# A change to a kernel

A Trainium2 kernel in raw Bass. Each change is traced through the code before it is run; then its result is given, and at the end why.

## The inputs

From the reference program:

~~~python
D_MODEL = 1024
BATCH = 1
SEQ = 256
DEPTH = 2
HEAD_DIM = 64
HEADS_PER_GROUP = 8
DILATION_GROUPS = ((128, 1), (512, 4), (2048, 16))
N_GROUPS = len(DILATION_GROUPS)
ATTN_WIDTH = N_GROUPS * HEADS_PER_GROUP * HEAD_DIM
ATTN_OUT_WIDTH = HEADS_PER_GROUP * HEAD_DIM
CONV_CH = D_MODEL
CONV_WIDTH = 31
D_FF = ((8 * D_MODEL // 3 + 255) // 256) * 256
IN_WIDTH = 3 * ATTN_WIDTH + 2 * CONV_CH + 2 * D_MODEL
ROPE_THETA = 10000.0
Q_BLOCK = 128
EPS = 1e-6
NEG = -1e30
RNN_WIDTH = 1024
RNN_BLOCKS = 16
RNN_CONV = 4
LRU_C = 8.0
NSA_HEADS = 16
NSA_KV_HEADS = 4
GQA_REP = NSA_HEADS // NSA_KV_HEADS
CMP_BLOCK = 32
CMP_STRIDE = 16
CMP_HIDDEN = 128
SLC_BLOCK = 64
SLC_TOPK = 4
WINDOW = 256
Q_CHUNK = 64
FORCE_BONUS = 1.0e4
ROPE_THETA_2 = 500000.0
ROPE_DIM = HEAD_DIM // 4
SC_WIDTH = D_MODEL
SC_CONV = 3
D_FF_2 = 2816
FFN_CONV = 3
NEG_2 = -1e30
AB_SPLITS = (RNN_WIDTH, RNN_WIDTH, NSA_HEADS * HEAD_DIM) + (NSA_KV_HEADS * HEAD_DIM,) * 6 + (3 * NSA_HEADS,)
def setup_inputs(seed=0):
    out = dict(first_inputs(seed))
    for name, value in second_inputs(seed + 1).items():
        if name != "x":
            out[name + "_2"] = value
    return out
def setup_inputs(seed=0):
    import zlib
    import numpy as np
    out = dict(_drawn_inputs(seed))
    spreads = {}
    factors = {'ffn1_norm': 2.679,
     'mix_norm': 3.199,
     'q_norm': 8.0,
     'k_norm': 8.0,
     'conv_ln_g': 2.694,
     'ffn2_norm': 3.201,
     'norm_ffn_post_2': 3.105,
     'lru_b_r_2': 8.0,
     'lru_b_i_2': 8.0,
     'cmp_pe_k_2': 45.493,
     'cmp_pe_v_2': 8.0,
     'sc_conv_b_2': 6.031,
     'ffn_conv_b_2': 3.492}
    for name, (base, spread) in spreads.items():
        noise = np.random.default_rng([zlib.crc32(name.encode()), seed]).standard_normal(out[name].shape)
        drawn = base * np.exp(spread * noise) if base else spread * noise
        out[name] = __import__('jax').numpy.asarray(drawn.astype(out[name].dtype))
    for name, factor in factors.items():
        out[name] = (out[name] * factor).astype(out[name].dtype)
    return out
~~~

## The kernel

This version passes the check below. Parts that the changes do not touch are left out, as marked.

~~~python
import math
from contextlib import ExitStack
import numpy as np
import concourse.bass as bass
from concourse import mybir
ALU = mybir.AluOpType
ACT = mybir.ActivationFunctionType
F32 = mybir.dt.float32
F32R = mybir.dt.float32r
X_AXIS = mybir.AxisListType.X
P = 128
D_MODEL = 1024
SEQ = 256
DEPTH = 2
KT = D_MODEL // P
TT = SEQ // P
D_FF = 2816
FT = D_FF // P
HD = 64
# ... lines 20 to 27 left out
NSA_HEADS = 16
NSA_KV = 4
NSA_REP = NSA_HEADS // NSA_KV
NSA_TILES = NSA_HEADS * HD // P
RNN_TAPS = 4
SHORT_TAPS = 3
CMP_BLOCK = 32
CMP_STRIDE = 16
N_CMP = (SEQ - CMP_BLOCK) // CMP_STRIDE + 1
HALF_BLOCK = CMP_STRIDE // 2
CMP_ROOM = 32
# ... lines 39 to 49 stand in the diff
        self.count, self.now, self.per, self.before = {}, None, {}, {}
    def next(self, sem, k=1):
        self.count[sem.name] = n = self.count.get(sem.name, 0) + k
        return n if self.now is None else self.now * self.per[sem.name] + n
    def last(self, sem):
        return self.count[sem.name]
    def skip(self, sem, k):
        self.count[sem.name] = self.count.get(sem.name, 0) + k
    def turn(self, i, per):
        self.now, self.per = i, {sem.name: k for sem, k in per}
        self.before = {name: self.count.get(name, 0) for name in self.per}
    def turned(self, number):
        for name, k in self.per.items():
            asked = self.count.get(name, 0) - self.before[name]
            assert asked == k, (name, asked, k)
            self.count[name] = self.before[name] + k * number
        self.now = None
def vector_columns():
    at, n = {}, 0
# ... lines 69 to 80 left out
        at[name, 0] = n
# ... lines 82 to 85 left out
for _name, _width in (("mean_all", P), ("one", 1), ("eps", 1),
                      ("identity", P), ("mean_head", P), ("rot", P), ("rot16", P),
                      ("dup0", P), ("dup1", P), ("rotdup0", P), ("rotdup1", P),
# ... lines 89 to 95 stand in the diff
def residue_order():
    return np.arange(SEQ).reshape(SEQ // 4, 2, 2).transpose(1, 0, 2).reshape(-1)
def shape_tables():
    t = {}
    eye = np.eye(P, dtype=np.float64)
    t["identity"] = eye
# ... lines 102 to 113 left out
    for par in range(2):
        pick = np.zeros((2, 1))
        pick[par] = 1.0
# ... lines 117 to 131 left out
    for q in range(TT):
        i = order[q * P:(q + 1) * P][:, None]
        own = order[q * P:(q + 1) * P][None, :]
        blocks = []
        for (window, dil), keys in zip(((128, 1), (512, 4), (2048, 16)), (order[None, :], own, own)):
            ok = ((i - keys) % dil == 0) & (np.abs(i - keys) // dil <= window // (2 * dil))
            blocks.append(np.where(ok, 0.0, NEG))
        t[f"mask{q}"] = np.concatenate(blocks, 1)
        i = q * P + np.arange(P)[:, None]
        t[f"causal{q}"] = np.where(np.arange((q + 1) * P)[None, :] <= i, 0.0, NEG)
        end = np.arange(N_CMP)[None, :] * CMP_STRIDE + CMP_BLOCK - 1
# ... lines 143 to 149 stand in the diff
def build(nc, x_in, weights, vecs_in, tables_in, bv_in, mod_in, out):
    with ExitStack() as ctx:
        def sb(name, *shape, dt=F32):
            return ctx.enter_context(nc.sbuf_tensor(name, [P, *shape], dt))
        def sem(name):
            return ctx.enter_context(nc.semaphore(name))
# ... lines 156 to 165 left out
        tabs = sb("tabs", N_TAB)
        gate_a = sb("gate_a", 2, SEQ)
        hid_hi_all = sb("hid_hi", NSA_KV * (2 * HALF_BLOCK + P), dt=F32R)
        hid_lo_all = sb("hid_lo", NSA_KV * (2 * HALF_BLOCK + P), dt=F32R)
        hid_hi = hid_hi_all[:, 0:2 * SEQ].rearrange("p (a b) -> p a b", a=2)
        hid_lo = hid_lo_all[:, 0:2 * SEQ].rearrange("p (a b) -> p a b", a=2)
# ... lines 172 to 181 stand in the diff
        rsum = sb("rsum", 2 * TT * NSA_HEADS)
        rrec = sb("rrec", 2 * TT * NSA_HEADS)
        ARENA = 20750
        arena = sb("arena", ARENA)
# ... lines 186 to 197 left out
        conv = take(KT, SEQ)
# ... lines 199 to 222 left out
        th = take(KT, SEQ)
        hk = take(NSA_KV * N_CMP)
# ... lines 225 to 231 stand in the diff
        s2 = kcs_row[:, 0:1024].rearrange("p (a b) -> p a b", a=2)
# ... lines 233 to 236 left out
        pt2 = mod_w_row[:, 0:1024].rearrange("p (a b) -> p a b", a=2)
# ... lines 238 to 246 left out
        bank = [ctx.enter_context(nc.psum_tensor(f"bank{i}", [P, 512], F32)) for i in range(8)]
# ... lines 248 to 252 left out
        def tab(name):
            at, width = TABLES[name]
            return tabs[:, at:at + width]
        def vec(name, l, k=0, width=1):
            at = VEC[name, l] + k
            return vecs[:, at:at + width]
        def rows(ap, n):
            return ap[:, None, :].broadcast_to([P, n, ap.shape[-1]])
        def cols(ap, n):
            return ap[:, :, None].broadcast_to([P, ap.shape[1], n])
# ... lines 263 to 273 left out
        hi_ready = sem("weight_high_parts_ready")
        lo_ready = [sem(f"weight_low_part_ready{i}") for i in range(SPLIT)]
# ... lines 276 to 278 left out
        dve_link = sem("dve_result_written")
# ... lines 280 to 289 left out
        gate_ready = sem("activated_gate_ready")
        gate_copied = sem("gate_tile_copied")
        gate_convolved = sem("gate_tile_convolved")
        hid_ready = sem("hidden_tile_ready")
# ... lines 294 to 298 left out
        hm_root = sem("head_root_ready")
# ... lines 300 to 306 stand in the diff
        conv_ready = sem("convolution_ready")
# ... lines 308 to 340 left out
        decay_ready = sem("decay_ready")
# ... lines 342 to 349 stand in the diff
        kcs_ready = sem("doubled_kv_ready")
# ... lines 351 to 381 left out
        def _(sp):
# ... lines 383 to 391 left out
            with sp.Fori(1, whole) as i:
                for n in range(RAW):
                    sp.wait_ge(lo_ready[n % SPLIT], i * (RAW // SPLIT) + (n // SPLIT + 1 - RAW // SPLIT))
                    tile = weights[bass.ds(i * RAW + n, 1)].rearrange("a p w -> (a p) w")
                    sp.dma_start(w_raw[:, n, :], tile).then_inc(w_full[n], 16)
            for n in range(whole * RAW, N_TILES):
                sp.wait_ge(lo_ready[n % SPLIT], (n - RAW) // SPLIT + 1)
# ... lines 399 to 403 left out
        def _(pool):
            for n in range(DEPTH * MOD_PARTS * KT):
                if n >= MOD_BUF:
                    pool.wait_ge(mod_w_used, n - MOD_BUF + 1)
                pool.dma_start(mod_w[:, n % MOD_BUF, :], mod_in[n]).then_inc(mod_w_full[n % MOD_BUF], 16)
        @block.tensor
        def _(pe):
# ... lines 411 to 414 left out
            def mm(o, lhs, rhs, start=True, stop=True, sig=None, share=False):
                ins = pe.matmul(o, lhs, rhs, start=start, stop=stop, skip_group_check=share)
                if sig is not None:
                    ins.then_inc(sig, 1)
                elif state["release"]:
                    ins.then_inc(w_used, 1)
                    state["release"] = False
                return ins
            def slot():
                n = state["tile"] % SPLIT
                pe.wait_ge(lo_ready[n], w.next(lo_ready[n]))
# ... lines 426 to 466 left out
            def column_pair(each=None, frees="pair", order=range(KT), between=None):
                b = pair_bank(frees)
                if each is h_ready:
                    normed_pair(b)
                    return
                column(half(b, 0), each, order=order)
                if between is not None:
                    between()
                column(half(b, 1), sig=pair_full, order=order)
# ... lines 476 to 480 left out
            def ffn(mod=False):
                def down(j, par, last=False):
                    n = slot()
                    pe.wait_ge(hid_ready, w.next(hid_ready))
                    for m in range(KT):
                        product(half(m // 2, m % 2), n, m, hid_hi[:, par, :], hid_lo[:, par, :],
# ... lines 487 to 508 stand in the diff
                mm(o, h_lo[:, kt, tok], w_hi[:, n, at], False, False, share=True)
                mm(o, h_hi[:, kt, tok], w_lo[:, n, at], False, last, sig, share=True)
# ... lines 511 to 530 left out
            def turn(o, src, sig=None):
                ins = pe.transpose(o, src, tab("identity"))
                if sig is not None:
                    ins.then_inc(sig, 1)
            def first_mixer(l):
                if l == 0:
# ... lines 537 to 546 stand in the diff
                    owed[k] = None
# ... lines 548 to 555 left out
                def spread_roots(i):
# ... lines 557 to 559 left out
                    for c in range(2):
                        for qt in range(TT):
                            for par in range(2):
                                at = (c * TT + qt) * 2 + par
                                mm(bank[6][par * HD:(par + 1) * HD, (c * TT + qt) * P:(c * TT + qt + 1) * P],
                                   head_roots[:, i % 2, at:at + 1].broadcast_to([P, HD]), tab("identity"),
                                   sig=spread_full if (c, qt, par) == (1, TT - 1, 1) else None)
                for i in range(QT):
# ... lines 568 to 578 stand in the diff
                        spread_roots(QT - 2)
# ... lines 580 to 589 stand in the diff
                    hd, qt = u // TT, u % TT
# ... lines 591 to 599 left out
                def turns(u):
# ... lines 601 to 624 left out
                column_pair()
                pe.wait_ge(ytm_ready, w.next(ytm_ready))
                for qt in range(TT):
# ... lines 628 to 640 stand in the diff
                    n = slot()
# ... lines 642 to 646 left out
                    if i == 1:
                        pe.wait_ge(csq_ready, w.next(csq_ready))
# ... lines 649 to 692 stand in the diff
                        mm(half(2 * kind + g // 2, g % 2), tab(f"dup{g % 2}"),
                           zk[:, kind, (g // 2) * SEQ:(g // 2 + 1) * SEQ],
                           sig=kdup_full if g == NSA_KV - 1 else None)
                column_pair()
                column_pair()
                def q_rotated(i):
                    if i >= 2:
                        pe.wait_ge(qrot_free, w.next(qrot_free))
                    mm(bank[6 + i % 2][:, :], tab("rot16"), qn[:, 2 * i:2 * i + 2, :].rearrange("p a b -> p (a b)"),
                       sig=qrot_full)
                def k_rotated(kind):
                    for g in range(NSA_KV):
                        src = zk[:, kind, (g // 2) * SEQ:(g // 2 + 1) * SEQ]
                        mm(half(g // 2, g % 2), tab(f"dup{g % 2}"), src)
                        mm(half(2 + g // 2, g % 2), tab(f"rotdup{g % 2}"), src,
                           sig=kr_full if g == NSA_KV - 1 else None)
# ... lines 709 to 760 left out
                for qt in range(TT):
                    for par in range(2):
                        for k in range(NSA_HEADS // 2):
                            hd = 2 * k + par
                            g, p0 = hd // NSA_REP, HD * par
                            mm(bank[par][:, k * CMP_ROOM:k * CMP_ROOM + N_CMP], q_half(qn, hd, qt),
                               kcmp[p0:p0 + HD, g * N_CMP:(g + 1) * N_CMP],
                               sig=cs_full if (par, k) == (1, NSA_HEADS // 2 - 1) else None)
# ... lines 769 to 789 left out
                def turns(u):
# ... lines 791 to 833 left out
            def short_conv_mixer():
                for m in range(KT):
                    column_pair(h_ready if m == 0 else None)
                for i in range(KT // 2):
                    column_pair(None, vc_sum)
                for i in range(KT // 2):
# ... lines 840 to 857 stand in the diff
                mean_squares()
# ... lines 859 to 865 stand in the diff
            w = Count()
# ... lines 867 to 873 stand in the diff
                while state["split"] <= min(upto, N_TILES - 1):
                    n = state["split"]
# ... lines 876 to 878 left out
                    act_f(w_hi[:, n % SPLIT, :], w_raw[:, n % RAW, :], ACT.Copy).then_inc(hi_ready, 1)
# ... lines 880 to 890 left out
            def squares(src, ready):
                for kt in range(KT):
                    if kt % 2 == 0 and ready is not None:
                        act.wait_ge(ready, w.next(ready))
                    act_f(work[:, kt, :], src[:, kt, :], ACT.Square).then_inc(sq_ready, 1)
                act.wait_ge(stat_full, w.next(stat_full))
                act_f(rinv[:, :], half(6, 0), ACT.Sqrt, bias=tab("eps")).then_inc(root_ready, 1)
            def norm(ready, shift):
                squares(x, ready)
                for kt in range(KT):
                    act.wait_ge(scaled, w.next(scaled))
                    act_f(h_hi[:, kt, :], work[:, kt, :], ACT.Identity,
                          bias=shift[:, kt:kt + 1] if shift is not None else 0.0).then_inc(h_high, 1)
# ... lines 904 to 908 left out
            def ffn_steps(step):
                t0 = state["tile"]
                high_parts(t0 + 2)
                with act.Fori(0, FT // 2 - 1) as i:
                    w.turn(i, [(pair_full, 2), (gate_convolved, 2 * (step is conv_step)), (w_used, 6)]
                           + [(s, 16) for s in w_full])
                    for j in range(2):
                        step(j, t0 + 3 * j)
                        high_parts(t0 + 3 * j + 5)
                w.turned(FT // 2 - 1)
                state["split"] += 3 * (FT - 4)
                for j in range(FT - 2, FT):
                    step(j % 2, t0 + 3 * j)
                    high_parts(min(t0 + 3 * j + 5, t0 + 3 * FT + 1))
                state["tile"], state["pair"] = t0 + 3 * FT, state["pair"] + FT
            def plain_step(par, t):
                act.wait_ge(pair_full, w.next(pair_full))
                act_f(gate_a[:, par, :], half(UP + par, 0), ACT.Silu).then_inc(gate_ready, 1)
            def conv_step(par, t):
                act.wait_ge(pair_full, w.next(pair_full))
                act_f(fpad[:, par, SHORT_TAPS - 1:], half(UP + par, 0), ACT.Copy).then_inc(gate_copied, 1)
                high_parts(t + 3)
                act.wait_ge(gate_convolved, w.next(gate_convolved))
                act_f(gate_a[:, par, :], gate_a[:, par, :], ACT.Silu).then_inc(gate_ready, 1)
            def heads(count, maxima, per, exponentials, turned, n_turned, beside):
                for u in range(count + 1):
# ... lines 935 to 937 left out
                    if u >= 1:
                        act.wait_ge(pt_full, w.next(pt_full))
                        n = n_turned(u - 1)
                        act_f(turned[:, (u - 1) % 2, 0:n], bank[2 + (u - 1) % 2][:, 0:n], ACT.Copy).then_inc(pt_ready, 1)
                    beside(u)
            def first_mixer(l):
# ... lines 944 to 946 left out
                for m in range(KT):
                    b, _ = next_pair()
                    act_f(gate_a[:, m % 2, :], half(b, 1), ACT.Sigmoid,
                          bias=vec("b_in", l, KT + m)).then_inc(gate_ready, 1)
                    high_parts(state["tile"] + 2)
                def head_root(i):
                    act.wait_ge(hm_full, w.next(hm_full))
                    act_f(head_roots[:, i % 2, :], bank[2][:, 4 * TT * (i % 2):4 * TT * (i % 2 + 1)], ACT.Sqrt,
                          bias=tab("eps")).then_inc(hm_root, 1)
# ... lines 956 to 1033 left out
            def recurrent_nsa_mixer():
# ... lines 1035 to 1107 left out
                for kind, o, ready in ((0, hk, hk_ready), (1, hv, hv_ready)):
                    at = kind * SEQ + NSA_KV
                    src = bank[3][:, at:at + NSA_KV * N_CMP].rearrange("p (n g) -> p g n", g=NSA_KV)
# ... lines 1111 to 1149 left out
            def short_conv_mixer():
                for m in range(KT):
                    b, _ = next_pair()
                    act_f(gate_a[:, m % 2, :], half(b, 0), ACT.Copy).then_inc(gate_copied, 1)
# ... lines 1154 to 1177 left out
            for l in range(DEPTH):
                act.wait_ge(mod_ready, w.next(mod_ready, MOD_PARTS))
# ... lines 1180 to 1183 left out
                ffn_steps(conv_step)
                squares(y, y_down)
# ... lines 1186 to 1192 stand in the diff
                v.scalar_tensor_tensor(tiny[:, 0, :], lam, -1.0, lam, ALU.mult, ALU.max).then_inc(lam_ready, 1)
                v.tensor_scalar(tiny[:, 5, :], lam, -1.0, 0.0, ALU.mult, ALU.max).then_inc(dve_link, 1)
# ... lines 1195 to 1216 left out
                v.memset(fpad[:, :, 0:SHORT_TAPS - 1], 0.0).then_inc(dve_link, 1)
                dve.wait_ge(dve_link, w.next(dve_link))
            def low_parts(upto):
                while state["split"] <= min(upto, N_TILES - 1):
                    n = state["split"]
                    dve.wait_ge(hi_ready, w.next(hi_ready))
                    v.tensor_tensor(w_lo[:, n % SPLIT, :], w_raw[:, n % RAW, :],
                                    w_hi[:, n % SPLIT, :].bitcast(F32), ALU.subtract
                                    ).then_inc(lo_ready[n % SPLIT], 1)
                    state["split"] += 1
# ... lines 1227 to 1284 left out
            def hidden(par):
                g, b = gate_a[:, par, :], UP + par
                dve.wait_ge(gate_ready, w.next(gate_ready))
                v.tensor_tensor(hid_hi[:, par, :], g, half(b, 1), ALU.mult)
                v.tensor_tensor(g, g, half(b, 1), ALU.mult).then_inc(dve_link, 1)
                dve.wait_ge(dve_link, w.next(dve_link))
                v.tensor_tensor(hid_lo[:, par, :], g, hid_hi[:, par, :].bitcast(F32), ALU.subtract
                                ).then_inc(hid_ready, 1)
            def gate_conv(par, j, at_w, at_b):
                dve.wait_ge(gate_copied, w.next(gate_copied))
                g = gate_a[:, par, :]
                for k in range(SHORT_TAPS):
                    src = fpad[:, par, k:k + SEQ]
                    tap = vecs[:, bass.ds(j * SHORT_TAPS + (at_w + k), 1)]
                    if k == 0:
                        ins = v.tensor_scalar(g, src, tap, vecs[:, bass.ds(j + at_b, 1)], ALU.mult, ALU.add)
                    else:
                        ins = v.scalar_tensor_tensor(g, src, tap, g, ALU.mult, ALU.add)
                    if k < SHORT_TAPS - 1:
# ... lines 1304 to 1335 stand in the diff
                for b in range(4):
                    dve.wait_ge(down_full, w.next(down_full))
                    if l is None:
                        v.scalar_tensor_tensor(x[:, 2 * b:2 * b + 2, :], two(bank[b][:, :]), 0.5,
                                               x[:, 2 * b:2 * b + 2, :], ALU.mult, ALU.add).then_inc(x_ready, 1)
                    else:
                        v.tensor_copy(y[:, 2 * b:2 * b + 2, :], two(bank[b][:, :])).then_inc(y_down, 1)
# ... lines 1343 to 1361 left out
            def first_mixer(l):
# ... lines 1363 to 1372 left out
                for m in range(KT):
                    b, free = next_pair(wait=False)
                    dve.wait_ge(gate_ready, w.next(gate_ready))
                    tokens = upad[:, m, CONV_PAD:CONV_PAD + SEQ].rearrange("p (a h l) -> p h a l", h=2, l=2)
                    for r in range(2):
                        at = slice(r * P, (r + 1) * P)
                        ins = v.scalar_tensor_tensor(
                            tokens[:, r], half(b, 0)[:, at].rearrange("p (a l) -> p a l", l=2), vec("b_in", l, m),
                            gate_a[:, m % 2, at].rearrange("p (a l) -> p a l", l=2), ALU.add, ALU.mult)
                    ins.then_inc(free, 1)
# ... lines 1383 to 1391 stand in the diff
                def q_or_k(i):
                    gain, g = "q" if i < QT // 2 else "k", (2 * i % QT) // GT
                    z, t2, root = z_buf[:, i % 2, :], sq_buf[:, i % 2, :], head_roots[:, i % 2, :]
# ... lines 1395 to 1398 left out
                    low_parts(state["tile"] + 2)
                    dve.wait_ge(rot_full, w.next(rot_full))
                    v.scalar_tensor_tensor(two(t2), two(bank[7][:, :]), vec(gain + "_gain_swapped", l, g),
                                           rows(tab("sin"), 2), ALU.mult, ALU.mult).then_inc(rot_free, 1)
# ... lines 1403 to 1412 stand in the diff
                w.skip(pair_full, QT)
                state["pair"] += QT
                advance()
                for i in range(QT):
# ... lines 1417 to 1426 stand in the diff
                    v.tensor_tensor(vt[:, :, i * SEQ:(i + 1) * SEQ], two(bank[b][:, :]),
                                    rows(v_bias[:, i * SEQ:(i + 1) * SEQ], TT), ALU.add).then_inc(free, 1)
                    some_taps(TAPS_V - TAPS_V // 2)
                    low_parts(state["tile"] + 2)
# ... lines 1431 to 1439 stand in the diff
                    v.tensor_tensor_reduce(scores_s[:, u % 2, :], bank[u % 2][:, :], tab(f"mask{qt}"), -SCALE, -4.0 * NEG,
# ... lines 1441 to 1476 left out
                for i in range(KT // 2):
# ... lines 1478 to 1480 left out
                    if i == 1:
# ... lines 1482 to 1485 left out
                        for kt in list(range(GT, KT)) + list(range(GT)):
                            v.tensor_tensor(conv[:, kt, :], conv[:, kt, :], rinv[:, :], ALU.mult).then_inc(cnorm, 1)
                        for kt in range(GT, KT):
# ... lines 1489 to 1495 stand in the diff
                    for c in range(2):
                        m = 2 * i + c
                        ins = v.scalar_tensor_tensor(t[:, c * SEQ:(c + 1) * SEQ], half(b, c), vec("b_conv_proj", l, m),
# ... lines 1499 to 1501 left out
                    v.memset(tiny[:, 7, :], 0.0).then_inc(dve_link, 1)
# ... lines 1503 to 1525 stand in the diff
                    v.scalar_tensor_tensor(o, o, 1.0, vec(name, l, 0, KT), ALU.add, ALU.mult).then_inc(mod_ready, 1)
            def recurrent_nsa_mixer():
                skip_pairs(2)
                v.memset(xpad[:, :, 0:RNN_TAPS - 1], 0.0)
                v.memset(kcs[HD:P, :, :, SEQ - 1:SEQ], 0.0)
# ... lines 1531 to 1538 stand in the diff
                    dve.wait_ge(kdup_full, w.next(kdup_full))
                    for b in range(2):
                        src = two(bank[2 * kind + b][:, :])
                        v.tensor_copy(kcs[0:HD, kind, 2 * b:2 * b + 2, :], src[0:HD])
                        ins = v.tensor_copy(kcs[HD:P, kind, 2 * b:2 * b + 2, 0:SEQ - 1], src[HD:P, :, 1:SEQ])
# ... lines 1544 to 1548 left out
                def rotate_q(i):
                    dve.wait_ge(qrot_full, w.next(qrot_full))
                    t = two(rtmp[:, i % 2, :])
                    v.tensor_tensor(t, two(bank[6 + i % 2][:, :]), rows(tab("sin16"), 2), ALU.mult).then_inc(qrot_free, 1)
# ... lines 1553 to 1572 left out
                def rotate_k(kind):
                    dve.wait_ge(kr_full, w.next(kr_full))
                    for b in range(2):
# ... lines 1576 to 1578 left out
                        v.tensor_tensor(o, two(bank[b][:, :]), rows(tab("cos16"), 2), ALU.mult).then_inc(dve_link, 1)
# ... lines 1580 to 1638 left out
                for g in range(NSA_KV):
                    src = bank[6][:, HD + g * HD:HD + (g + 1) * HD]
                    ins = v.tensor_tensor(v4[:, g], rows(src, NSA_REP), cols(tab("own_rep"), HD), ALU.mult)
                ins.then_inc(cmp_ready, 1)
                for qt in range(TT):
                    dve.wait_ge(cs_full, w.next(cs_full))
                    by_parity = scc.rearrange("p (h par) n -> p par h n", par=2)
                    for par in range(2):
                        src = bank[par][:, 0:NSA_HEADS // 2 * CMP_ROOM].rearrange(
# ... lines 1648 to 1664 left out
                    v.scalar_tensor_tensor(rc, rc, tab(f"seen{qt}"), gate, ALU.mult, ALU.mult).then_inc(dve_link, 1)
# ... lines 1666 to 1674 left out
                def add_branches(lot):
                    qt, g = lot // NSA_KV, lot % NSA_KV
                    k0, n = 2 * NSA_REP * lot, 2 * NSA_REP
                    dve.wait_ge(o_full, w.next(o_full, NSA_REP))
# ... lines 1679 to 1684 left out
                    v.tensor_tensor(otmp.rearrange("p (k d) -> p k d", d=HD),
                                    bank[6 + lot % 2][:, :].rearrange("p (k d) -> p k d", d=HD),
                                    cols(rrec[:, k0:k0 + n], HD), ALU.mult).then_inc(o_free, 1)
# ... lines 1688 to 1730 left out
                for i in range(KT // 2):
                    b, _ = next_pair()
# ... lines 1733 to 1735 left out
            def short_conv_mixer():
                v.memset(vpad[:, :, 0:SHORT_TAPS - 1], 0.0)
                for m in range(KT):
                    b, free = next_pair(wait=False)
                    dve.wait_ge(gate_copied, w.next(gate_copied))
# ... lines 1741 to 1745 left out
                for i in range(KT // 2):
                    b, _ = next_pair()
# ... lines 1748 to 1752 left out
                for i in range(KT // 2):
                    b, _ = next_pair()
# ... lines 1755 to 1757 left out
            for l in range(DEPTH):
                norm(vec("ffn1_norm", l, 0, KT))
# ... lines 1760 to 1770 stand in the diff
                if l == 0:
# ... lines 1772 to 1784 left out
def weight_tiles(a):
# ... lines 1786 to 1788 left out
    def ffn(gate, up, down):
        g, u = block_tiles(gate), block_tiles(up)
        d = down.reshape(FT, P, TILE)
        add(g[0]), add(u[0])
        for j in range(1, FT):
            add(g[j]), add(u[j]), add(d[j - 1])
        add(d[FT - 1])
# ... lines 1796 to 1912 left out
~~~

## The check

Each version is built for the chip and then run in the instruction-level simulator with its race detector on. The run must end, and the outputs must be finite and agree with the reference within bounds. A version can fail by a data race, a semaphore race, a deadlock, NaN or inf, wrong values, a read of memory that it has not written, or a refusal by the build. The simulator fills memory that was never written with NaN and refuses most reads of bytes that still belong to an earlier tile.

## Change 1, to the kernel above

~~~diff
--- before.py
+++ after.py
@@ -39,11 +39,12 @@
 SCALE = 1.0 / math.sqrt(HD)
 MOD_PARTS = 6
 RAW = 6
-MOD_BUF = 3
+MOD_BUF = 2
 SPLIT = 3
 TILE = KT * P
 TAPS_GLU, TAPS_QK, TAPS_V, TAPS_HEADS = 8, 6, 6, 6
 UNIT_GATES = 12
+MOD_TURNS = (3, 4, 3)
 RNN_UNITS = (10, 12, 14, 16, 18, 20, 22, 24)
 class Count:
     def __init__(self):
@@ -89,7 +90,7 @@
                       ("cos", SEQ), ("sin", SEQ), ("cos16", SEQ), ("sin16", SEQ),
                       ("mask0", 4 * P), ("mask1", 4 * P), ("causal0", P), ("causal1", 2 * P),
                       ("cmp0", N_CMP), ("cmp1", N_CMP), ("seen0", 1), ("seen1", 1),
-                      ("own_rep", NSA_REP), ("pick", 4)):
+                      ("own_rep", NSA_REP)):
     TABLES[_name] = (N_TAB, _width)
     N_TAB += _width
 NORM_TAB = P + 2
@@ -143,7 +144,6 @@
         t[f"cmp{q}"] = np.where(end <= i, 0.0, NEG)
         t[f"seen{q}"] = (i >= CMP_BLOCK - 1).astype(np.float64)
     t["own_rep"] = np.kron(np.eye(NSA_REP), np.ones((CMP_ROOM, 1)))
-    t["pick"] = np.eye(P)[:, ::P // 4]
     t["one"] = np.ones((P, 1))
     t["eps"] = np.full((P, 1), EPS)
     return np.concatenate([t[n] for n in TABLES], 1).astype(np.float32)
@@ -172,10 +172,10 @@
         op_hi = hid_hi_all[:, :].rearrange("p (g n) -> p g n", g=NSA_KV)
         op_lo = hid_lo_all[:, :].rearrange("p (g n) -> p g n", g=NSA_KV)
         fpad = sb("fpad", 2, SHORT_TAPS - 1 + SEQ)
-        mod_w = sb("mod_w_buf", MOD_BUF, TILE)
+        mod_room = sb("mod_w_buf", MOD_BUF + 2, TILE)
+        mod_w, mod_sum = mod_room[:, 0:MOD_BUF], mod_room[:, MOD_BUF:]
         modv = sb("modv", DEPTH, MOD_PARTS, KT)
-        c_act = sb("c_act", KT, P // 4)
-        mod_rows = sb("mod_rows", 2 * P)
+        c_act = sb("c_act", KT)
         decay = sb("decay", KT)
         tiny = sb("tiny", 8, KT)
         nmax = sb("nmax", 2 * TT * NSA_HEADS)
@@ -225,7 +225,7 @@
         hv = take(NSA_KV * N_CMP)
         hb = take(2)
         kcs_row = kcs.rearrange("p a b c -> p (a b c)")
-        mod_w_row = mod_w[:, :, :].rearrange("p a b -> p (a b)")
+        mod_w_row = mod_room[:, :, :].rearrange("p a b -> p (a b)")
         kcmp = zk[:, 0, 0:NSA_KV * N_CMP]
         hrep = kcs_row[:, 0:512].rearrange("p (a b c) -> p a b c", a=NSA_KV, b=NSA_REP)
         v4 = kcs_row[:, 512:1536].rearrange("p (a b c) -> p a b c", a=NSA_KV, b=NSA_REP)
@@ -300,7 +300,6 @@
         head_recip = sem("head_reciprocal_root_ready")
         spread_full = sem("head_roots_spread_in_psum")
         rot_full = sem("rotated_in_psum")
-        z_turned = sem("rotary_sum_ready")
         rot_free = sem("rotation_bank_free")
         qk_ready = sem("q_or_k_pair_ready")
         conv_link = sem("conv_tap_added")
@@ -342,8 +341,6 @@
         c_ready = sem("c_activated")
         mod_w_full = [sem(f"mod_weight_full{i}") for i in range(MOD_BUF)]
         mod_w_used = sem("mod_weight_used")
-        mod_row_full = sem("mod_rows_in_psum")
-        mod_row_taken = sem("mod_rows_taken")
         mod_col_full = sem("mod_columns_in_psum")
         mod_ready = sem("mod_vectors_ready")
         kdup_full = sem("doubled_kv_in_psum")
@@ -487,22 +484,20 @@
                                 j == 0 and m % 2 == 0, last, down_full if last and m % 2 else None, share=True)
                     slot_done()
                 column_pair(h_ready, None)
-                if mod:
-                    mod_tiles(2)
                 column_pair(None, None)
-                if mod:
-                    mod_tiles(2)
                 down(0, 0)
                 t0, p0 = state["tile"], state["pair"]
-                with pe.Fori(0, (FT - 2) // 2) as i:
-                    w.turn(i, [(s, 2) for s in lo_ready] + [(hid_ready, 2)])
-                    for s in range(2):
-                        column_pair(None, None)
-                        down(1, (1 + s) % 2)
-                w.turned((FT - 2) // 2)
+                turns = MOD_TURNS if mod else (sum(MOD_TURNS),)
+                for k, number in enumerate(turns):
+                    with pe.Fori(0, number) as i:
+                        w.turn(i, [(s, 2) for s in lo_ready] + [(hid_ready, 2)])
+                        for s in range(2):
+                            column_pair(None, None)
+                            down(1, (1 + s) % 2)
+                    w.turned(number)
+                    if k < len(turns) - 1:
+                        mod_cols()
                 state["tile"], state["pair"] = t0 + 3 * (FT - 2), p0 + FT - 2
-                if mod:
-                    mod_cols()
                 down(FT - 1, (FT - 1) % 2, last=True)
             def token_product(o, tok, kt, n, at, first, last, sig=None):
                 mm(o, h_hi[:, kt, tok], w_hi[:, n, at], first, False, share=True)
@@ -537,10 +532,6 @@
                     pe.wait_ge(tabs_loaded, w.next(tabs_loaded, 16))
                 for m in range(KT):
                     column_pair(h_ready if m == 0 else None)
-                    if m < 4:
-                        mod_tiles(1)
-                    if m == 5:
-                        mod_cols()
                 def qk_stats(i):
                     k = i % 2
                     pe.wait_ge(owed[k], w.next(owed[k]))
@@ -568,11 +559,6 @@
                     column_pair(between=(lambda: spread_roots(i - 2)) if i >= 2 else None)
                     if i >= 1:
                         qk_stats(i - 1)
-                    if i < KT:
-                        mod_tiles(1, 3)
-                    if i == KT + 1:
-                        mod_cols(3)
-                mod_tiles(2, 3)
                 for i in range(QT // 2):
                     token_pair()
                     if i == 0:
@@ -580,10 +566,6 @@
                         qk_stats(QT - 1)
                     if i == 1:
                         spread_roots(QT - 1)
-                    if i < 5:
-                        mod_tiles(2 if i == 0 else 1, 3)
-                    else:
-                        mod_cols(3)
                 pe.wait_ge(qk_ready, w.next(qk_ready))
                 w.skip(rot_free, 1)
                 def scores(u):
@@ -628,13 +610,11 @@
                     for b in range(GT):
                         turn(bank[2 + qt][:, b * P:(b + 1) * P], y_tm[:, qt, b * P:(b + 1) * P],
                              yt_full if (qt, b) == (TT - 1, GT - 1) else None)
-                mod_tiles(2)
                 column_pair()
                 pe.wait_ge(conv_ready, w.next(conv_ready))
                 for kt in range(KT):
                     mm(half(6, 0), tab("mean_all"), conv[:, kt, :], kt == 0, kt == KT - 1,
                        cmean_full if kt == KT - 1 else None)
-                mod_tiles(2)
                 pe.wait_ge(ya_ready, w.next(ya_ready))
                 for i in range(KT // 2):
                     b = pair_bank()
@@ -649,44 +629,24 @@
                         for kt in range(KT):
                             mm(half(6, 1), tab("mean_all"), work[:, kt, :], kt == 0, kt == KT - 1,
                                cvar_full if kt == KT - 1 else None)
-                        mod_tiles(2)
-                mod_tiles(2)
                 column_pair(csplit, order=list(range(GT, KT)) + list(range(GT)))
-                mod_cols()
                 for i in range(1, KT // 2):
                     column_pair(order=list(range(GT, KT)) + list(range(GT)))
                 for i in range(KT // 2):
                     column_pair(gmix_ready if i == 0 else None, res_pair)
-            def mod_tiles(count, b=7):
-                for _ in range(count):
-                    n = state["mod"]
-                    part, kt = divmod(n, KT)
-                    state["mod"] += 1
-                    if n == 0:
-                        pe.wait_ge(c_ready, w.next(c_ready))
-                    if kt == 0 and part:
-                        pe.wait_ge(mod_ready, w.next(mod_ready))
-                    pe.wait_ge(mod_w_full[n % MOD_BUF], w.next(mod_w_full[n % MOD_BUF], 16))
-                    blocks = mod_w[:, n % MOD_BUF, :].rearrange("p (h j c) -> p j h c", h=2, j=4)
-                    for j in range(4):
-                        rows = slice(j * P // 4, (j + 1) * P // 4)
-                        mm(bank[b][rows, 0:2 * P].rearrange("p (h c) -> p h c", h=2), c_act[:, kt, :], blocks[:, j],
-                           kt == 0, kt == KT - 1, mod_w_used if j == 3 else None)
-                    if kt == KT - 1:
-                        pe.wait_ge(mod_w_used, n + 1)
-                        pe.sem_inc(mod_row_full, 1)
-            def mod_cols(b=7):
-                pe.wait_ge(mod_row_taken, w.next(mod_row_taken))
-                for h in range(2):
-                    mm(bank[b][:, 2 * P + 4 * h:2 * P + 4 * h + 4], mod_rows[:, h * P:(h + 1) * P], tab("pick"),
-                       sig=mod_col_full if h else None)
+            def mod_cols():
+                part = state["mod"]
+                state["mod"] += 1
+                pe.wait_ge(mod_w_used, KT * (part + 1))
+                release, state["release"] = state["release"], False
+                for m in range(KT):
+                    mm(bank[7][:, m:m + 1], mod_sum[:, part % 2, m * P:(m + 1) * P], tab("one"),
+                       sig=mod_col_full if m == KT - 1 else None)
+                state["release"] = release
             def recurrent_nsa_mixer():
                 column_pair(h_ready)
-                mod_tiles(2)
                 column_pair()
-                mod_tiles(2)
                 column_pair()
-                mod_cols()
                 column_pair()
                 for kind in range(2):
                     for g in range(NSA_KV):
@@ -840,18 +800,14 @@
                     column_pair(bgv_ready if i == 0 else None, y_pair)
             for l in range(DEPTH):
                 mean_squares()
-                ffn(l > 0)
-                mod_tiles(2)
+                ffn(True)
                 mean_squares()
-                mod_tiles(2)
+                mod_cols()
                 first_mixer(l)
-                mod_tiles(2)
                 mean_squares()
-                mod_tiles(2)
                 ffn(True)
-                mod_tiles(2)
                 mean_squares()
-                mod_tiles(2)
+                mod_cols()
             for l in range(DEPTH):
                 mean_squares()
                 recurrent_nsa_mixer() if l == 0 else short_conv_mixer()
@@ -859,7 +815,7 @@
                 mean_squares()
                 ffn()
                 mean_squares()
-            assert state["mod"] == DEPTH * MOD_PARTS * KT
+            assert state["mod"] == DEPTH * MOD_PARTS
             assert state["tile"] == N_TILES, (state["tile"], N_TILES)
         @block.scalar
         def _(act):
@@ -867,7 +823,7 @@
             state = {"pair": 0, "tile": 0, "split": 0}
             act_f = nc.scalar.activation
             def first_vectors():
-                act_f(c_act[:, :, :], cols(vec("c", 0, 0, KT), P // 4), ACT.Silu).then_inc(c_ready, 1)
+                act_f(c_act[:, :], vec("c", 0, 0, KT), ACT.Silu).then_inc(c_ready, 1)
                 act.wait_ge(lam_ready, w.next(lam_ready))
                 act_f(tiny[:, 1, :], tiny[:, 0, :], ACT.Exp, scale=-1.0).then_inc(lam_exp, 1)
             def high_parts(upto):
@@ -1186,7 +1142,7 @@
         @block.vector
         def _(dve):
             w = Count()
-            state = {"pair": 0, "conv": 0, "tile": 0, "split": 0, "part": 0}
+            state = {"pair": 0, "conv": 0, "tile": 0, "split": 0, "part": 0, "mod": 0}
             v = nc.vector
             def first_vectors():
                 lam = vec("lam", 0, 0, KT)
@@ -1304,32 +1260,35 @@
                         ins.then_inc(dve_link, 1)
                         dve.wait_ge(dve_link, w.next(dve_link))
                 ins.then_inc(gate_convolved, 1)
-            def ffn_steps(l=None, mod=False):
+            def ffn_steps(l=None):
                 assert state["pair"] % 2 == 0
                 t0 = state["tile"]
-                links = 2 if l is None else 2 * SHORT_TAPS
+                links = 2 * SHORT_TAPS
                 at = None if l is None else (VEC["ffn_conv_w", l], VEC["ffn_conv_b", l])
                 low_parts(t0 + 2)
-                with dve.Fori(0, FT // 2 - 1) as i:
-                    w.turn(i, [(gate_ready, 2), (dve_link, links), (hi_ready, 6), (gate_copied, 2 * (l is not None))])
-                    for j in range(2):
-                        if at:
+                if at:
+                    with dve.Fori(0, FT // 2 - 1) as i:
+                        w.turn(i, [(gate_ready, 2), (dve_link, links), (hi_ready, 6), (gate_copied, 2)])
+                        for j in range(2):
                             gate_conv(j, i * 2 + j, *at)
                             low_parts(t0 + 3 * j + 3)
-                        hidden(j)
-                        low_parts(t0 + 3 * j + 5)
-                w.turned(FT // 2 - 1)
-                if mod:
-                    mod_copy()
-                state["split"] += 3 * (FT - 4)
-                for j in range(FT - 2, FT):
-                    if at:
+                            hidden(j)
+                            low_parts(t0 + 3 * j + 5)
+                    w.turned(FT // 2 - 1)
+                    state["split"] += 3 * (FT - 4)
+                    for j in range(FT - 2, FT):
                         gate_conv(j % 2, j, *at)
                         low_parts(t0 + 3 * j + 3)
-                    hidden(j % 2)
-                    low_parts(min(t0 + 3 * j + 5, t0 + 3 * FT + 1))
-                if mod:
-                    mod_vector()
+                        hidden(j % 2)
+                        low_parts(min(t0 + 3 * j + 5, t0 + 3 * FT + 1))
+                else:
+                    for j in range(FT):
+                        hidden(j % 2)
+                        low_parts(min(t0 + 3 * j + 3, t0 + 3 * FT + 1))
+                        mod_tiles(2 if j < 2 else 1)
+                        low_parts(min(t0 + 3 * j + 5, t0 + 3 * FT + 1))
+                        if j - 2 in (2 * MOD_TURNS[0], 2 * sum(MOD_TURNS[:2])):
+                            mod_vector()
                 state["tile"] = t0 + 3 * FT
                 w.skip(pair_full, FT)
                 state["pair"] += FT
@@ -1383,9 +1342,7 @@
                     if m >= 2:
                         some_taps(TAPS_GLU - TAPS_GLU // 2)
                     low_parts(state["tile"] + 2)
-                    if m == 4:
-                        mod_copy()
-                    if m == 6:
+                    if m == 2:
                         mod_vector()
                     if m >= 2:
                         some_taps(TAPS_GLU // 2)
@@ -1403,10 +1360,10 @@
                     v.scalar_tensor_tensor(two(z), two(z), vec(gain + "_gain", l, g), rows(tab("cos"), 2),
                                            ALU.mult, ALU.mult).then_inc(dve_link, 1)
                     dve.wait_ge(dve_link, w.next(dve_link))
-                    v.tensor_tensor(z, z, t2, ALU.add).then_inc(z_turned, 1)
+                    v.tensor_tensor(z, z, t2, ALU.add).then_inc(dve_link, 1)
                 def scale_heads(i):
                     dst, t0 = (qf if i < QT // 2 else kf), 2 * i % QT
-                    dve.wait_ge(z_turned, w.next(z_turned))
+                    dve.wait_ge(dve_link, w.next(dve_link))
                     dve.wait_ge(spread_full, w.next(spread_full))
                     v.tensor_tensor(dst[:, t0:t0 + 2, :], two(bank[6][:, :]), two(z_buf[:, i % 2, :]), ALU.mult
                                     ).then_inc(qk_ready, 1)
@@ -1417,10 +1374,6 @@
                     advance()
                     q_or_k(i)
                     some_taps(TAPS_QK)
-                    if i == KT - 1:
-                        mod_copy(3)
-                    if i == KT + 1:
-                        mod_vector(3)
                 dve.wait_ge(v_bias_full, w.next(v_bias_full, 16))
                 for i in range(QT // 2):
                     b, free = next_pair(2 if i else 0)
@@ -1431,9 +1384,6 @@
                     some_taps(TAPS_V // 2)
                     if i == 1:
                         scale_heads(QT - 1)
-                    if i == 4:
-                        mod_copy(3)
-                mod_vector(3)
                 for u in range(units):
                     dve.wait_ge(sc_full, w.next(sc_full))
                     qt = u % TT
@@ -1489,7 +1439,6 @@
                             conv_low(kt, True)
                 for kt in range(GT):
                     conv_low(kt, kt % 2 == 0)
-                mod_copy()
                 for i in range(KT // 2):
                     b, free = next_pair()
                     t = sq_buf[:, i % 2, :]
@@ -1503,23 +1452,34 @@
                     dve.wait_ge(dve_link, w.next(dve_link))
                     v.tensor_tensor(gmix[:, 2 * i:2 * i + 2, :], gmix[:, 2 * i:2 * i + 2, :], two(t), ALU.add
                                     ).then_inc(gmix_sum, 1)
-                    if i == 0:
-                        mod_vector()
                 split_low(gmix, gmix_ready)
                 for i in range(KT // 2):
                     b, _ = next_pair()
                     v.tensor_tensor(x[:, 2 * i:2 * i + 2, :], two(bank[b][:, :]), x[:, 2 * i:2 * i + 2, :], ALU.add
                                     ).then_inc(res_pair, 1)
-            def mod_copy(b=7):
-                dve.wait_ge(mod_row_full, w.next(mod_row_full))
-                v.tensor_copy(mod_rows[:, :], bank[b][:, 0:2 * P]).then_inc(mod_row_taken, 1)
-            def mod_vector(b=7):
+            def mod_tiles(count):
+                for _ in range(count):
+                    n = state["mod"]
+                    state["mod"] += 1
+                    part, kt = divmod(n, KT)
+                    if n == 0:
+                        dve.wait_ge(c_ready, w.next(c_ready))
+                    else:
+                        dve.wait_ge(mod_w_used, n)
+                    dve.wait_ge(mod_w_full[n % MOD_BUF], w.next(mod_w_full[n % MOD_BUF], 16))
+                    o, src, c = mod_sum[:, part % 2, :], mod_w[:, n % MOD_BUF, :], c_act[:, kt:kt + 1]
+                    if kt == 0:
+                        ins = v.tensor_scalar(o, src, c, None, ALU.mult)
+                    else:
+                        ins = v.scalar_tensor_tensor(o, src, c, o, ALU.mult, ALU.add)
+                    ins.then_inc(mod_w_used, 1)
+            def mod_vector():
                 l, part = divmod(state["part"], MOD_PARTS)
                 state["part"] += 1
                 name = {1: "mix_pre", 2: "mix_post", 4: "ffn_pre", 5: "ffn_post"}.get(part)
                 o = modv[:, l, part, :]
                 dve.wait_ge(mod_col_full, w.next(mod_col_full))
-                v.tensor_tensor(o, bank[b][:, 2 * P:2 * P + KT], vec("mod_b", l, part * KT, KT), ALU.add
+                v.tensor_tensor(o, bank[7][:, 0:KT], vec("mod_b", l, part * KT, KT), ALU.add
                                 ).then_inc(dve_link if name else mod_ready, 1)
                 if name:
                     dve.wait_ge(dve_link, w.next(dve_link))
@@ -1531,8 +1491,6 @@
                 def xr_pair(i):
                     b, free = next_pair()
                     v.tensor_copy(xpad[:, 2 * i:2 * i + 2, RNN_TAPS - 1:], two(bank[b][:, :])).then_inc(free, 1)
-                mod_copy()
-                mod_vector()
                 xr_pair(0)
                 xr_pair(1)
                 for kind in range(2):
@@ -1760,11 +1718,12 @@
                 if l == 0:
                     low_parts(2)
                     first_vectors()
-                ffn_steps(None, l > 0)
+                ffn_steps()
                 first_mixer(l)
                 norm(vec("ffn2_norm", l, 0, KT))
-                ffn_steps(None, True)
+                ffn_steps()
                 final_norm(l)
+                mod_vector()
             for l in range(DEPTH):
                 dve.wait_ge(mod_ready, w.next(mod_ready, MOD_PARTS))
                 norm(modv[:, l, 1, :], modv[:, l, 0, :])
~~~

### Trace

1. Hunks in order.
 - Constants: `MOD_BUF` 3 to 2; `MOD_TURNS = (3, 4, 3)` added.
 - Tables: `pick` leaves the list and the tables.
 - SBUF: `mod_room` of 4 tiles, split into `mod_w` and `mod_sum`; `c_act` becomes [P, 8]; `mod_rows` goes; `mod_w_row` views `mod_room`.
 - Semaphores: `z_turned`, `mod_row_full` and `mod_row_taken` go.
 - PE `ffn`: one loop becomes up to three, with `mod_cols()` between. All `mod_tiles` calls leave PE (banks 7 and 3); the new `mod_cols` writes bank 7, columns 0 to 7.
 - ACT: `c_act` is no longer broadcast.
 - DVE: `ffn_steps` is unrolled when `l` is None, with `mod_tiles` on DVE; `mod_vector` moves to j = 8 and 16, m == 2, and after `final_norm`; the `z` sum signals `dve_link`.

2. Is the arithmetic the same? The old blocks view `(h j c)` has h=2, j=4, c=128, and `pick` put row group j into column 4h+j, so column m came from tile columns m*128 to m*128+127. The new sum is mod_sum[p, :] = Σ_kt mod_w·c[p,kt], and `mm(bank[7][:, m:m + 1], mod_sum[:, part % 2, m * P:(m + 1) * P], tab("one"))` sums over p. The Trainium skill's TensorE page gives `lhsT.T @ rhs`, so output row c of column m is that same sum. Values agree up to fp32 order.

3. Tile and part counts. There are 2·6·8 = 96 tiles. Each FFN gives 2+2+20 = 24, and four FFNs give 96. PE calls `mod_cols` twice inside each FFN and once after, 3·4 = 12, meeting `state["mod"] == DEPTH * MOD_PARTS`. DVE calls `mod_vector` at j=8, j=16 and once later, also 12. Counts close.

4. Input slots. For n=2 the DMA waits `mod_w_used >= n - MOD_BUF + 1` = 1, so tile 0 has been consumed; n=95 waits 94, so tile 93 has been consumed. Each slot has its own full semaphore, raised by 16 and counted by DVE alone. Only DVE now raises `mod_w_used`. Tile n on DVE waits `mod_w_used >= n`, which also covers the read-after-write on `o` and satisfies the skill's VectorE warning that same-engine order alone is unsafe. At n=0 the wait is on `c_ready`, raised by the ACT write of `c_act`. `kt == 0` overwrites `o`, so no unwritten sum is read.

5. Can `mod_sum` be overwritten while PE reads it? Tiles finished after step j number j+3 for j≥1. Part 0 ends at j=5, part 1 runs j=6 to 13, part 2 runs j=14 to 21. Part 2 reuses buffer 0 at j=14; `mod_vector` at j=8 already waited for `mod_col_full` of part 0. Part 3 reuses buffer 1 at the next FFN's j=0, after part 1's wait at j=16. Part 4 starts at that FFN's j=6, after the m == 2 wait for part 2. Part 6 reuses buffer 0 after part 4's wait at j=16. Part 7 follows the wait for part 5 after `final_norm`. Closed each time by `dve.wait_ge(mod_col_full, ...)`.

6. Does PE deadlock in `mod_cols`? After 3 trips PE has issued columns through j=7 and down through 6. It waits for 8 tiles, which DVE reaches at j=5. After 7 trips columns reach 15 and down 14; 16 tiles are reached at j=13. DVE's waits at j=8 and 16 come after `hidden(8)` and `hidden(16)`, whose columns PE issues after the respective `mod_cols`. The third call waits for 24, reached at j=21, before the final norm. `mod_vector` after `final_norm` needs only a PE call that waits for no later DVE work. No cycle.

7. Loop counting. 3+4+3 = 10 = (22-2)/2. Each trip uses six weight tiles, 2 per `lo_ready`, and two `hid_ready`. `w.turned(number)` adds exactly that many before the next loop starts. Traced pairs advance by 2 and tiles by 6 per body, so slot (mod 3) and pair parity are unchanged; `state` is then set absolutely. The pending weight release could have been put on a `mod_cols` matmul, but `release, state["release"] = state["release"], False` and the restore leave it for the next weight matmul.

8. Unrolled DVE FFN. `hidden(j % 2)` takes matching counts from `w.next`. `low_parts(t0+3j+3)` only splits the former request in two; the last limit is still t0+67. ACT's `high_parts(t0 + 3 * j + 5)` supplies them in the same order. The convolution path retains 2 links per `gate_conv` and 1 per `hidden`, six per trip, equal to `2 * SHORT_TAPS`.

9. Bank 7. Part 1's columns are written only after `mod_w_used` reaches 16; DVE's read of part 0 at j=8 precedes tile 15 in its strict FIFO, with waits between. In `first_mixer`, the read at m == 2 precedes the DVE work on which later q/k use of bank 7 depends. Each column group starts and stops alone; the PSUM page says `first_mm` clears bits, not data, so earlier columns survive. `down` uses banks 0 to 3 and the statistic bank 6; the old code already held bank 7 through these spans. The removed bank 3 and 7 work takes only its own waits with it.

10. Is `tab("one")` loaded before the first FFN, when PE has not yet reached `tabs_loaded`? `NORM_TAB = P + 2` covers `mean_all`, `one` and `eps`, columns 0 to 129, and `one` is column 128. The norm before that FFN needs the same span. The load line itself is left out. No printed use of `pick` remains.

11. `z_turned` replaced by `dve_link`: could another link pair fall between the increment and the wait in `scale_heads`? A pair in between would make its own wait one too low. Printed code between is `some_taps`, `low_parts` and the V evacuation; the `mod_vector(3)` calls that could have intervened are removed. In the printed lines, `scale_heads(QT - 1)` at V i=1 follows the last sum directly in link terms. The earlier calls are in left-out lines; PE's order (`spread_roots(i-2)` before `qk_stats(i-1)`) is consistent with a call before the next `z` multiply. `advance` and `some_taps` bodies are left out; a separate `conv_link` exists for taps. Nothing printed breaks the count.

12. Aliases and space. `pt2` over `mod_room` belongs to the later mixers; by then DVE has waited for `mod_col_full` of part 11, so tiles and sums are finished. Space changes by +4096 -1024 -992 -16 = +2064 bytes per partition; the total cannot be formed from the printed lines.

13. New operands: `tensor_scalar` and `scalar_tensor_tensor` take fp32 SBUF with a [P, 1] scalar, all starting at partition 0; the matmul takes SBUF in and writes one PSUM column. All legal.

14. Weighing: the riskiest new access is DVE rewriting `mod_sum` under PE's reads, closed by the `mod_col_full` waits in step 5. What remains is the unseen `dve_link` users in step 11 and the unseen space total. No printed line yields a fault, so the forecast is a pass.

Verdict before the run: it passes the check (chance of passing: 80 in 100).

### Result

The version passed the check. It also gave the right result on a Trainium2 chip.

## Why change 1 passed

A near version deadlocked:

~~~text
DeadlockException: Deadlock detected!
simulate(): machine quiescent with 42 timeline(s) still parked — deadlock:
  core 0 I-12465: parked on SemWait { wait: SyncWait { sync_type: semaphore, id: 113, ant_name: Some("weight_tiles_used"), wait_mode: sem_ge_reg, wait_value: None, wait_reg: Some("Activation_tmp_12462") }, receive_overhead_ns: 8 }
  core 0 I-15114: parked on SemWait { wait: SyncWait { sync_type: semaphore, id: 109, ant_name: Some("weight_high_parts_ready"), wait_mode: sem_ge_imm, wait_value: Some(37), wait_reg: None }, receive_overhead_ns: 7 }
[cut]
~~~

From that version to this one:

~~~diff
--- before.py
+++ after.py
@@ -639,7 +639,9 @@
                 state["mod"] += 1
                 pe.wait_ge(mod_w_used, KT * (part + 1))
+                release, state["release"] = state["release"], False
                 for m in range(KT):
                     mm(bank[7][:, m:m + 1], mod_sum[:, part % 2, m * P:(m + 1) * P], tab("one"),
                        sig=mod_col_full if m == KT - 1 else None)
+                state["release"] = release
             def recurrent_nsa_mixer():
                 column_pair(h_ready)
~~~

The fragile point is the pending weight release. `mm` puts `w_used` on the next matmul without `sig` when `state["release"]` is set, then clears it. The loop body is traced once, so its release state at entry must match that at exit: then each trip gives six increments for six tiles, which ACT counts as `(w_used, 6)`. `release, state["release"] = state["release"], False` and `state["release"] = release` carry the pending release past `mod_cols`.

Without them, the first `mod_cols` matmul takes it. The next loop is traced with no release at entry but one pending at exit: five increments per trip, and one lost on every later trip. In the first FFN, 23 tiles are used before the second loop. Two of its trips make 35 used but only 33 signalled. Splitting tile index 36 into its slot of three should need 34; the 34th would come from the matmul that needs tile 36 itself.

This fits ACT parked on `weight_tiles_used` and another wait on `weight_high_parts_ready` at 37, likely DVE's `low_parts`. ACT's exact wait line and the `slot_done` body are left out. The rule comes from the code.

The trace in hindsight. The forecast was right. Step 7 decided it: it names the restoring lines, though not that a taken release costs one increment on each later trip. The riskiest access chosen, `mod_sum` in step 5, is sound but is not what broke the near version. Step 9 is false in "the old code already held bank 7 through these spans": before the change the layer 0 first FFN ran as `ffn(l > 0)`, with no modulation work; its use of bank 7 is new. Steps 10, 11 and 12 rested on left-out lines (table load, other `dve_link` users, space total); the pass settles them for the simulator, and the chip result was also right.

To carry over. When helper matmuls go between hardware loops whose bodies are traced once, check that deferred emitter state, such as a pending semaphore release, is the same at each body's entry and exit, so the increments per trip match the waiter's count.
